# A change to a kernel

A Trainium2 kernel in Tile. Each change is traced through the code before it is run; then its result is given, and at the end why.

## The inputs

From the reference program:

~~~python
D_MODEL = 1024
BATCH = 1
SEQ = 2048
DEPTH = 2
GRID_W = 64
CTX_LEN = 256
HEAD_DIM = 64
MIX_WIDTH = D_MODEL
GROUP_WIDTH = MIX_WIDTH // 2
N_Q_HEADS = GROUP_WIDTH // HEAD_DIM
N_KV_HEADS = N_Q_HEADS // 4
KV_WIDTH = N_KV_HEADS * HEAD_DIM
HYENA_WIDTH = GROUP_WIDTH
HYENA_ORDER = 2
HYENA_SHORT_CONV = 3
HYENA_EMB = 33
HYENA_HIDDEN = 64
HYENA_DECAY_TARGET = 1e-2
HYENA_SHORT_DECAY_PCT = 0.3
HYENA_LONG_DECAY_PCT = 1.5
Q_BLOCK = 128
WINDOW = 128
NA_ROWS = 8
NA_COLS = 16
ROPE_THETA = 10000.0
EPS = 1e-6
NEG_INF = -1e30
N_EVEN = (DEPTH + 1) // 2
N_ODD = DEPTH // 2
EVEN_SPLITS = (GROUP_WIDTH, KV_WIDTH, KV_WIDTH, (HYENA_ORDER + 1) * HYENA_WIDTH, GROUP_WIDTH, HYENA_WIDTH)
ODD_SPLITS = (GROUP_WIDTH, KV_WIDTH, KV_WIDTH, GROUP_WIDTH, GROUP_WIDTH, GROUP_WIDTH, GROUP_WIDTH, GROUP_WIDTH)
IN_WIDTH = sum(EVEN_SPLITS)
kernel_name = "hybrid_flow_backbone"
_drawn_inputs = setup_inputs
def setup_inputs(seed: int = 0) -> dict:
    key = jax.random.key(seed)
    keys = iter(jax.random.split(key, 32))
    def nrm(shape, std):
        return std * jax.random.normal(next(keys), shape, jnp.float32)
    n_filter_out = HYENA_ORDER * 2 * HYENA_WIDTH
    n_hy_in = (HYENA_ORDER + 1) * HYENA_WIDTH
    return {
        'x': nrm((BATCH, SEQ, D_MODEL), 1.0),
        'c': nrm((BATCH, D_MODEL), 1.0),
        'ctx': nrm((BATCH, CTX_LEN, D_MODEL), 1.0),
        'c_ctx': nrm((D_MODEL,), 1.0),
        'norm_g': 1.0 + nrm((DEPTH, D_MODEL), 0.1),
        'w_ada': nrm((DEPTH, D_MODEL, 3 * D_MODEL), D_MODEL ** -0.5),
        'b_ada': nrm((DEPTH, 3 * D_MODEL), 0.01),
        'w_in': nrm((DEPTH, D_MODEL, IN_WIDTH), D_MODEL ** -0.5),
        'w_out': nrm((DEPTH, MIX_WIDTH, D_MODEL), MIX_WIDTH ** -0.5),
        'glob_q_norm': 1.0 + nrm((N_EVEN, HEAD_DIM), 0.1),
        'glob_k_norm': 1.0 + nrm((N_EVEN, HEAD_DIM), 0.1),
        'hy_conv_w': nrm((N_EVEN, HYENA_SHORT_CONV, n_hy_in), HYENA_SHORT_CONV ** -0.5),
        'hy_conv_b': nrm((N_EVEN, n_hy_in), 0.01),
        'hy_w1': nrm((N_EVEN, HYENA_EMB, HYENA_HIDDEN), HYENA_EMB ** -0.5),
        'hy_b1': nrm((N_EVEN, HYENA_HIDDEN), 0.01),
        'hy_w2': nrm((N_EVEN, HYENA_HIDDEN, HYENA_HIDDEN), HYENA_HIDDEN ** -0.5),
        'hy_b2': nrm((N_EVEN, HYENA_HIDDEN), 0.01),
        'hy_freq': 1.0 + nrm((N_EVEN, HYENA_HIDDEN), 0.1),
        'hy_w3': nrm((N_EVEN, HYENA_HIDDEN, n_filter_out), HYENA_HIDDEN ** -0.5),
        'hy_skip': nrm((N_EVEN, HYENA_ORDER, HYENA_WIDTH), 0.5),
        'win_q_norm': 1.0 + nrm((N_ODD, HEAD_DIM), 0.1),
        'win_k_norm': 1.0 + nrm((N_ODD, HEAD_DIM), 0.1),
        'win_sink': nrm((N_ODD, N_Q_HEADS), 0.5),
        'nat_q_norm': 1.0 + nrm((N_ODD, HEAD_DIM), 0.1),
        'nat_k_norm': 1.0 + nrm((N_ODD, HEAD_DIM), 0.1),
        'nat_rpb': nrm((N_ODD, N_Q_HEADS, 2 * NA_ROWS - 1, 2 * NA_COLS - 1), 0.1),
    }
def setup_inputs(seed=0):
    import zlib
    import numpy as np
    out = dict(_drawn_inputs(seed))
    spreads = {}
    factors = {'ctx': 8.0,
     'glob_q_norm': 8.0,
     'glob_k_norm': 8.0,
     'win_q_norm': 8.0,
     'win_k_norm': 21.414,
     'win_sink': 8.0,
     'nat_q_norm': 8.0,
     'nat_k_norm': 8.0,
     'nat_rpb': 200.0}
    for name, (base, spread) in spreads.items():
        noise = np.random.default_rng([zlib.crc32(name.encode()), seed]).standard_normal(out[name].shape)
        drawn = base * np.exp(spread * noise) if base else spread * noise
        out[name] = jnp.asarray(drawn.astype(out[name].dtype))
    for name, factor in factors.items():
        out[name] = (out[name] * factor).astype(out[name].dtype)
    return out
~~~

## The kernel

This version passes the check below. Parts that the changes do not touch are left out, as marked.

~~~python
import math
from contextlib import ExitStack
import numpy as np
import concourse.bass as bass
from concourse import mybir
from concourse.masks import make_identity
F32 = mybir.dt.float32
BF16 = mybir.dt.bfloat16
F32R = mybir.dt.float32r
AF = mybir.ActivationFunctionType
ALU = mybir.AluOpType
AX = mybir.AxisListType
PSUM = bass.MemoryType.PSUM
DRAM = bass.MemoryType.DRAM
P = 128
# ... lines 16 to 25 left out
def flow_kernel(tc, I, C, out):
    nc = tc.nc
    with ExitStack() as ctx:
        kern(ctx, tc, nc, I, C, out)
def kern(ctx, tc, nc, I, C, out):
    cp = ctx.enter_context(tc.tile_pool(name="cp", bufs=1))
    dr = ctx.enter_context(tc.tile_pool(name="dr", bufs=1, space=DRAM))
    V, S, G, T = nc.vector, nc.scalar, nc.gpsimd, nc.tensor
# ... lines 34 to 47 left out
    S.activation(th, cc, AF.Tanh, scale=0.5)
    V.scalar_tensor_tensor(out=th, in0=th, scalar=1.0, in1=cc, op0=ALU.add, op1=ALU.mult)
    for j in range(2):
        V.tensor_scalar(out=sil[:, :, j], in0=th[:, j, :], scalar1=0.5, scalar2=None, op0=ALU.mult)
# ... lines 52 to 72 left out
    def ada_mods(layer, sb, tag, nb, ps, tags, ngc, pa):
# ... lines 74 to 82 left out
        for cd in range(2):
            V.scalar_tensor_tensor(out=gs[:, 1, cd, :], in0=gs[:, 1, cd, :], scalar=1.0, in1=ngc, op0=ALU.add, op1=ALU.mult)
        mods[layer] = gs
    def ada_gates(layer, pa):
        modM[layer] = M = cp.tile([64, 512], F32, tag=f"modM{layer}", name=f"modM{layer}")
        S.copy(M, pa[0:64, :])
    def rsqrt(sb, y, v, w, tag, bufs=2):
        S.activation(y, v, AF.Sqrt)
        V.reciprocal(y, y)
        t = sb.tile([P, w], F32, tag=tag, name="rsq", bufs=bufs)[:y.shape[0], :y.shape[1]]
        V.tensor_tensor(out=t, in0=v, in1=y, op=ALU.mult)
        V.tensor_tensor(out=t, in0=t, in1=y, op=ALU.mult)
        V.tensor_scalar(out=t, in0=t, scalar1=-0.5, scalar2=1.5, op0=ALU.mult, op1=ALU.add)
        V.tensor_tensor(out=y, in0=y, in1=t, op=ALU.mult)
    def cmul(sb, Y, pX, pH, real0, nb=2):
        cmul_h(Y, cmul_x(sb, pX, nb), pH, real0)
    def cmul_x(sb, pX, nb):
        lo, hi = slice(0, 64), slice(64, P)
        X = sb.tile([P, 512], F32, tag="cmX", name="cmX", bufs=nb)
        A = sb.tile([P, 512], F32, tag="cmt", name="cmt", bufs=nb)
        S.copy(A, pX)
        S.copy(X[lo], pX[hi])
        S.copy(X[hi], pX[lo])
        return A, X
    def cmul_h(Y, AX_, pH, real0):
        lo, hi = slice(0, 64), slice(64, P)
        A, X = AX_
        V.tensor_tensor(out=A, in0=pH, in1=A, op=ALU.mult)
        V.tensor_tensor(out=X, in0=pH, in1=X, op=ALU.mult)
        V.tensor_tensor(out=Y[lo], in0=A[lo], in1=A[hi], op=ALU.subtract)
        V.tensor_tensor(out=Y[hi], in0=X[lo], in1=X[hi], op=ALU.add)
# ... lines 114 to 125 left out
    XA = dr.tile([2, 64, 64, 512], F32, tag="XA", name="XA")
    XC = dr.tile([2, 32, 2, 64, 512], F32, tag="XC", name="XC")
# ... lines 128 to 135 left out
    def qk_evac(sb, pst, ps, nh, tt, dst, rt, npt, r0):
# ... lines 137 to 140 left out
        V.tensor_reduce(out=ss[:, :nh], in_=sq[:, :n].rearrange("p (h d) -> p h d", d=64), axis=AX.X, op=ALU.add)
        V.tensor_scalar(out=ss[:, :nh], in0=ss[:, :nh], scalar1=1.0 / 64, scalar2=EPS, op0=ALU.mult, op1=ALU.add)
# ... lines 143 to 147 left out
        V.tensor_tensor(out=x3, in0=p3, in1=rs[:, :nh].unsqueeze(2).to_broadcast([P, nh, 64]), op=ALU.mult)
# ... lines 149 to 151 left out
        if rp is not None and tt < 16:
            G.tensor_tensor(out=x3, in0=x3, in1=gr.unsqueeze(1).to_broadcast([P, nh, 64]), op=ALU.mult)
            t2 = sb.tile([P, 512], F32, tag="t2", name=f"t2{tt}", bufs=1)
            xs = xn[:, :n].rearrange("p (h a b) -> p h a b", b=2, a=32)[:, :, :, ::-1]
            G.tensor_tensor(out=t2[:, :n].rearrange("p (h a b) -> p h a b", b=2, a=32), in0=xs,
                            in1=rp[:, 1, tt - r0, :].rearrange("p (a b) -> p a b", b=2).unsqueeze(1).to_broadcast([P, nh, 32, 2]), op=ALU.mult)
            V.tensor_tensor(out=q3, in0=x3, in1=rp[:, 0, tt - r0, :].unsqueeze(1).to_broadcast([P, nh, 64]), op=ALU.mult)
            G.tensor_tensor(out=qn[:, :n], in0=qn[:, :n], in1=t2[:, :n], op=ALU.add)
# ... lines 160 to 167 left out
        for b in range(2):
            pb = pt[64 * b:64 * b + 64, :np_, :]
            S.copy(tv[0:64, b, :np_, :], pb)
            V.tensor_tensor(out=tv[64:P, b, :np_, :], in0=pb, in1=tv[0:64, b, :np_, :].bitcast(F32), op=ALU.subtract)
        nc.sync.dma_start(dst.rearrange("h p t -> p h t"), tq[:, :nh, :].bitcast(F32))
    def mm3(*jobs):
        for kt in range(8):
            for ps, a, b in jobs:
# ... lines 176 to 181 left out
    def load_w(src, n):
        his, los = [], []
        slots = [r for r in rings for _ in range(r[2])]
        raw = rings[0][0] if raws[0] is None else raws[0]
        m = 512 // n
        for kt in range(0, 8, m):
# ... lines 188 to 193 left out
            S.copy(hi, w)
            G.tensor_tensor(out=lo, in0=w, in1=hi.bitcast(F32), op=ALU.subtract)
# ... lines 196 to 199 left out
    class Proj:
        def load_rope(self):
# ... lines 202 to 204 left out
            nc.sync.dma_start(self.rp[:, :, :n, :], C['rope'][:, :, t0:t0 + n, :])
        def __init__(self, layer, rg, hp, sb, lp, ps, npt, mms):
            self.layer, self.rg, self.hp, self.sb, self.lp, self.ps, self.npt = layer, rg, hp, sb, lp, ps, npt
            self.mms = [m for m in mms for _ in range(m[2])]
# ... lines 209 to 226 left out
        def stats(self, blk, xs):
# ... lines 228 to 232 left out
            V.tensor_scalar(out=ssq[:, :nt], in0=ssq[:, :nt], scalar1=1.0 / 1024, scalar2=EPS, op0=ALU.mult, op1=ALU.add)
# ... lines 234 to 237 left out
        def norm(self, blk, xs):
            gs, (cd, t0, n, j) = mods[self.layer], blk
            hi, lo = self.hT[j]
            for kt in range(8):
# ... lines 242 to 248 left out
                V.tensor_tensor(out=lo[:, kt, :], in0=h, in1=hi[:, kt, :].bitcast(F32), op=ALU.subtract)
        def blocks(self, cx):
            return [b for b in self.g if cx or not b[0]]
        def rows(self, f0, nf, cx, ev):
            wl = load_w(I['w_in'][self.layer][:, f0:f0 + nf], nf)
            todo = [(j, i * P, (16 if cd else t0 // P) + i) for cd, t0, n, j in self.blocks(cx) for i in range(n // P)]
            for k in range(0, len(todo), 1):
# ... lines 256 to 258 left out
                for ps, j, off, tt in out:
                    ev(ps, tt)
        def cols(self, f0, gate, dst, cx):
            sb = self.rg
            wl = load_w(I['w_in'][self.layer][:, f0:f0 + 512], 512)
            for cd, t0, n, j in self.blocks(cx):
                gt = 2048 if cd else t0
                for ft in range(4):
# ... lines 267 to 271 left out
                    if gate:
                        S.activation(o[:, :n], ps[:, :n], AF.Tanh, scale=0.5)
                        V.scalar_tensor_tensor(out=o[:, :n], in0=o[:, :n], scalar=1.0, in1=ps[:, :n], op0=ALU.add, op1=ALU.mult)
# ... lines 275 to 280 left out
        def ev_v(self, dst):
            def f(ps, tt):
                vt = self.rg.tile([P, 512], F32, tag="bo", name="vt", bufs=3)
                S.copy(vt, ps)
                nc.sync.dma_start(dst[tt], vt)
            return f
        def ev_kv(self, gain, dk, dv):
            gr = self.gain(gain)
            def f(ps, tt):
                qk_evac(self.sb, self.ps, ps[:, 0:128], 2, tt, dk[:, :, tt * P:(tt + 1) * P], (self.rp, gr), self.npt, self.r0)
                vt = self.sb.tile([P, P], F32, tag="vt", name="vt", bufs=2)
                S.copy(vt, ps[:, 128:256])
                nc.sync.dma_start(dv[tt], vt)
            return f
    def finish_y(sb, y, ft, t0, n, yT=yT, tags=("yhi", "ylo"), bufs=2, eng=None):
        hi = sb.tile([P, 512], F32R, tag=tags[0], name="yhi", bufs=bufs)
        lo = sb.tile([P, 512], F32R, tag=tags[1], name="ylo", bufs=bufs)
        S.copy(hi[:, :n], y)
        (eng or V).tensor_tensor(out=lo[:, :n], in0=y, in1=hi[:, :n].bitcast(F32), op=ALU.subtract)
# ... lines 300 to 302 left out
    def stack(dst, src):
        for i in range(2):
            S.copy(dst[i][half[i]], src[half[i]])
            V.tensor_tensor(out=dst[i][half[1 - i]], in0=src[half[i]], in1=dst[i][half[i]].bitcast(F32), op=ALU.subtract)
    SC = 7
    def scr(sb, nm):
        return sb.tile([P, 512], F32, tag="s", name=nm, bufs=SC)
    def sine(sb, dst, ps, b, fr, n):
        a = scr(sb, "sna")[:, :n]
        k = scr(sb, "snk")[:, :n]
        V.tensor_scalar(out=a, in0=ps, scalar1=b, scalar2=fr, op0=ALU.add, op1=ALU.mult)
        V.tensor_scalar(out=k, in0=a, scalar1=1.0 / PI2, scalar2=MAGIC, op0=ALU.mult, op1=ALU.add)
        V.tensor_scalar(out=k, in0=k, scalar1=MAGIC, scalar2=None, op0=ALU.subtract)
        for c in (PIA, PIB):
            V.scalar_tensor_tensor(out=a, in0=k, scalar=-c, in1=a, op0=ALU.mult, op1=ALU.add)
        V.tensor_scalar(out=a, in0=a, scalar1=3.1415925, scalar2=-3.1415925, op0=ALU.min, op1=ALU.max)
# ... lines 319 to 321 left out
    def filter_loads(sb, ztiles):
        zf, ld = {}, []
        D = dict(zf=zf)
        def add(nm, t, *pairs):
# ... lines 326 to 334 left out
        feats(256, C['zfc'], 0)
        t = new("w1", 33, 64)
        add("w1", t, (t, I['hy_w1'][0]))
        t = new("pc", P, 3)
        add("pc", t, *[(t[:, i:i + 1], twice(I[nm][0], 1, [[1, 1]])) for i, nm in enumerate(('hy_b1', 'hy_b2', 'hy_freq'))])
        t = new("w2", P, 64)
        add("w2", t, (t, twice(I['hy_w2'][0], 64, [[1, 64]])))
        for c in range(0, 2048, 512):
            feats(2048, C['zf'], c)
        t = new("dl", P, 512)
        add("dl", t, (t, bcast_rows(C['delta'][0], P)))
        t = new("dscc", P, 4)
        add("dscc", t, (t, C['dscc']))
# ... lines 348 to 354 left out
        add("dsc", t, (t, C['dsc']))
        D["dA"] = t = scr(sb, "dA")[:, 0:P]
        ld.append(lambda t=t: nc.sync.dma_start(t, C['dftAf']))
        return D, ld
    rc = [cp.tile([P, 2, 4], F32, tag=f"rc{i}", name=f"rc{i}") for i in range(2)]
    def filters(sb, ps, D):
# ... lines 361 to 363 left out
        def split(hi, lo, src):
            S.copy(hi, src)
            V.tensor_tensor(out=lo, in0=src, in1=hi.bitcast(F32), op=ALU.subtract)
# ... lines 367 to 371 left out
        hd, hc = new("hd", P, 2048, dt=F32), [new("st", P, 512, bufs=2 * 1)[:, 0:256] for _ in range(2)]
        diag = [[new(f"bd{i}{j}", P, 4, 2, 2, 32) for j in range(2)] for i in range(2)]
        for t in diag[0] + diag[1]:
            G.memset(t.bitcast(F32), 0.0)
# ... lines 376 to 392 left out
        def taps(nq, mm, dcol, behind, ctxt):
            acc = {}
            first = []
            wait = []
            for q in list(range(1, nq)) + [0]:
                dec = scr(sb, "dec")
                S.activation(dec, dl, AF.Exp, scale=dcol[:, q:q + 1])
                for o in range(2):
# ... lines 401 to 407 left out
                    if o not in acc:
                        acc[o] = sb.tile([P, 512], F32, tag=f"acc{o}", name=f"acc{o}")
                        V.tensor_copy(acc[o], sq)
                    else:
                        G.tensor_tensor(out=acc[o], in0=acc[o], in1=sq, op=ALU.add)
                    if not q:
                        first.append(tp)
# ... lines 415 to 420 left out
            for o in range(2):
                pt = ps.tile([P, 512], F32, tag="x", name="pss", bufs=3)
                for k in range(4):
                    T.matmul(pt[:, k:k + 1], acc[o][:, k * P:(k + 1) * P], ones[:, 0:1], start=True, stop=True)
                v = sb.tile([P, 4], F32, tag="ssv", name="ssv", bufs=2)
                V.tensor_scalar(out=v, in0=pt[:, 0:4], scalar1=EPS, scalar2=None, op0=ALU.add)
# ... lines 427 to 434 left out
                V.tensor_tensor(out=first[o][0:1, :], in0=first[o][0:1, :], in1=v, op=ALU.add)
                behind(o, 0, first[o])()
# ... lines 437 to 452 left out
        def emit_l(o, q, tp):
            st = [new("st", P, 512, bufs=2 * 1) for _ in range(2)]
            split(*st, tp)
            return lambda: stage_a(o, q, st)
        def stage_a(o, q, st):
            pA = ps.tile([P, 512], F32, tag="x", name="pA", bufs=3)
            for i, (x, y) in enumerate(three):
                T.matmul(pA, (dAh, dAl)[x], st[y], start=(i == 0), stop=(i == 2))
            ev = scr(sb, "fev")
            cnt[0] += 1
            if cnt[0] % 2:
                V.tensor_copy(ev, pA)
            else:
                S.copy(ev, pA)
            nc.sync.dma_start(fA[o, 2 * q:2 * q + 2].rearrange("j c d -> (j c) d"), ev)
# ... lines 468 to 479 left out
        V.tensor_scalar(out=w[:, 8:12, :], in0=w[:, 8:12, :], scalar1=0.5, scalar2=None, op0=ALU.mult)
        return w
    def sconv(u, k, n, t0, w, nat, prm):
# ... lines 483 to 486 left out
        V.scalar_tensor_tensor(out=prm, in0=nat(u[:, 0:n]), scalar=w[:, k, 0:1], in1=prm, op0=ALU.mult, op1=ALU.add)
        V.scalar_tensor_tensor(out=prm, in0=nat(u[:, 2:n + 2]), scalar=w[:, k, 2:3], in1=prm, op0=ALU.mult, op1=ALU.add)
    def quarters(dst, even, odd):
        V.tensor_tensor(out=dst[:, 0], in0=even[:, 0], in1=even[:, 1], op=ALU.add)
        V.tensor_tensor(out=dst[:, 1], in0=even[:, 0], in1=even[:, 1], op=ALU.subtract)
        return [[dst[:, 0]], [dst[:, 1]], [odd[:, 0], odd[:, 1]], [odd[:, 0], odd[:, 1]]]
    def ctx_hyena(sb, ps):
        w = conv_weights(1)
        zc = sb.tile([P, 3, 2, 512], F32, tag="zc", name="zc")
        for part in range(3):
# ... lines 497 to 502 left out
            for t in range(2):
# ... lines 504 to 506 left out
                S.copy(zc[:, part, t, :], pt.rearrange("p a b -> p (a b)"))
        src = zc[:, 0]
        for o in range(2):
# ... lines 510 to 513 left out
            V.tensor_tensor(out=even, in0=tpc[:, 0:2], in1=tpc[:, 2:4], op=ALU.add)
            odd = tpc[:, 0:2]
            V.tensor_tensor(out=odd, in0=odd, in1=tpc[:, 2:4], op=ALU.subtract)
            hs, xs = quarters(tpc[:, 2:4], even, odd), quarters(sb.tile([P, 2, 512], F32, tag="te", name="xe", bufs=1), src, src)
            for m in range(4):
                dF = sb.tile([P, 2, P], F32, tag="dF", name="dF", bufs=2)
                nc.sync.dma_start(dF, C['dftF'][:, :, m * P:(m + 1) * P])
# ... lines 521 to 527 left out
            zn = zc[:, 0]
            for t in range(2):
                dI = sb.tile([P, 4, P], F32, tag="dI", name="dI", bufs=2)
                nc.sync.dma_start(dI, C['dftI'][:, :, t * P:(t + 1) * P])
# ... lines 532 to 534 left out
                V.tensor_tensor(out=zn[:, t, :], in0=pY, in1=zc[:, o + 1, t, :], op=ALU.mult)
            src = zn
# ... lines 537 to 545 left out
    def first_stage(sb):
        dA = sb.tile([P, P], F32, tag="dA", name="dA")
        nc.sync.dma_start(dA, C['dftA'])
        hi = sb.tile([P, P], F32R, tag="dAh", name="dAh")
        lo = sb.tile([P, P], F32R, tag="dAl", name="dAl")
        S.copy(hi, dA)
        V.tensor_tensor(out=lo, in0=dA, in1=hi.bitcast(F32), op=ALU.subtract)
# ... lines 553 to 561 left out
    def latent_conv(sb, ps, pool2, ztile, etile):
        w = convw[0] = conv_weights(0)
        dA = first_stage(sb)[0]
        for part, ch in [(p, h) for p in range(2) for h in range(2)]:
            ucs = []
            for ct in (2 * ch, 2 * ch + 1):
                k = part * 4 + ct
                uc = sb.tile([P, 64, 32], F32, tag="uc", name="uc", bufs=4)
                for hf in range(2):
# ... lines 571 to 580 left out
                    for j in (0, 2):
                        V.scalar_tensor_tensor(out=prm, in0=v[j], scalar=w[:, k, j:j + 1], in1=prm, op0=ALU.mult, op1=ALU.add)
                ucs.append(uc.rearrange("p s n -> p (s n)"))
            cs = slice(256 * ch, 256 * ch + 256)
            for g in range(0, 16, 2):
# ... lines 586 to 592 left out
                if part == 1:
                    if g % 4 == 0:
                        zt = etile().rearrange("p (g c) -> p g c", c=256)
                    S.copy(zt[:, g % 4:g % 4 + 2, :], pt)
                    if g % 4:
                        nc.sync.dma_start(zD[g - 2:g + 2, :, cs].rearrange("g p c -> p g c"), zt)
                    continue
                zt = [ztile(g // 2 % 2).rearrange("p (g c) -> p g c", c=256) for _ in range(2)]
                stack(zt, pt)
                ev = etile().rearrange("p (h g c) -> p h g c", h=2, c=256)
                for h in range(2):
                    pA = ps.tile([P, 2, 256], F32, tag="x", name="hpA", bufs=3)
                    dA(pA, zt, h)
                    (S.copy if h else V.tensor_copy)(ev[:, h], pA)
                    nc.sync.dma_start(XA[0].rearrange("(g h j) r d -> h (j r) g d", h=2, j=2)[h, :, g:g + 2, cs], ev[:, h])
    def hyena_steps(sb, ps):
        dA = first_stage(sb)[1]
        dD = sb.tile([P, 64], F32, tag="hdD", name="hdD")
        nc.sync.dma_start(dD, C['dftD'])
        yb = sb.tile([P, 4, 2048], F32, tag="yb", name="yb")
# ... lines 613 to 632 stand in the diff
            if b == 3:
                G.memset(u[:, 513:514], 0.0)
            nc.sync.dma_start(u[:, lo - t0 + 1:hi - t0 + 1], u0[k, :, lo:hi])
            gt = sb.tile([P, 512], F32, tag="hz", name="hgt", bufs=2)
            nc.sync.dma_start(gt, g0[4 + ct, :, t0:t0 + 512])
            y = yb[:, ct, t0:t0 + 512]
            S.activation(y, u[:, 1:513], AF.Identity, bias=w[:, k, 3:4], scale=w[:, k, 1:2])
            for j in (0, 2):
                if j == 0:
                    V.scalar_tensor_tensor(out=y, in0=u[:, j:j + 512], scalar=w[:, k, j:j + 1], in1=y, op0=ALU.mult, op1=ALU.add)
                else:
                    t = sb.tile([P, 512], F32, tag="hzn", name="hx2", bufs=2)
                    S.activation(t, u[:, j:j + 512], AF.Copy, scale=w[:, k, j:j + 1])
                    G.tensor_tensor(out=y, in0=y, in1=t, op=ALU.add)
            G.tensor_tensor(out=y, in0=y, in1=gt, op=ALU.mult)
        def load_k(o, k2):
# ... lines 649 to 659 stand in the diff
            pC = bank("hpC")
# ... lines 661 to 667 stand in the diff
            D["X", o, k2] = cmul_x(sb, pX, 1)
        def forward_h(o, k2):
            pH = bank("hpH")
            T.matmul(pH, D["dB", o, k2 // 4][:, k2 % 4, :], D.pop(("in", o, k2))[1], start=True, stop=True)
            D["Y", o, k2] = Y = sb.tile([P, 512], F32, tag="hY", name="hY", bufs=3)
            cmul_h(Y, D.pop(("X", o, k2)), pH, k2 == 0)
            if o == 0 and k2 % 2:
                last_gate(*divmod(k2 // 2, 4))
        def load_g(o, g):
            if o == 0:
                xt = sb.tile([P, 512], F32, tag="hz", name="hx", bufs=2)
                nc.sync.dma_start(xt, zD[g])
                D["xt", g] = xt
# ... lines 681 to 687 stand in the diff
        def last(o, g):
            D["pD", o, g] = pD = bank("hpD")
            for h, di in enumerate(D.pop(("di", o, g))):
                T.matmul(pD[64 * h:64 * h + 64, :], dD, di, start=True, stop=True)
# ... lines 692 to 697 stand in the diff
        def after(o, g):
            zn = D.pop(("zn", o, g))
            if o == 0:
                stage_a(1, g, zn)
            else:
                pt = ps.tile([P, 4, P], F32, tag="h", name="hpt", bufs=HB)
                for ct in range(4):
                    T.transpose(pt[:, ct, :], zn[:, ct * P:(ct + 1) * P], ident)
                yv = yb.rearrange("p c (n g j) -> p g c j n", g=16, j=4)[:, g]
                V.tensor_tensor(out=yv, in0=pt.rearrange("p c (j n) -> p c j n", j=4), in1=yv, op=ALU.mult)
        def finish():
            for ct in range(4):
                for b in range(4):
                    finish_y(sb, yb[:, ct, b * 512:b * 512 + 512], 4 + ct, b * 512, 512, tags=("hev", "hev"), bufs=2, eng=(G, V)[(b + ct) % 2])
        steps = []
        for o in range(2):
            for k2 in range(32):
                early = [(lambda: None) if k2 < 2 else lambda o=o, k2=k2: inv(o, k2 - 2)]
# ... lines 716 to 727 stand in the diff
        K2 = [sb.tile([65, 2304], F32R, tag=f"K2{h}", name="K2") for h in range(2)]
        vt = sb.tile([P, 18, P], F32, tag="V", name="V")
        def load_k(h):
            G.memset(K2[h][64:65].bitcast(F32), 1.0)
            for s in range(2):
                nc.sync.dma_start(K1[h][64 * s:64 * s + 64].bitcast(F32), qk0[8 + h, 0:64, :])
            nc.sync.dma_start(K2[h][0:64].bitcast(F32), qk0[8 + h, 64:128, :])
        CH = [(c, min(512, 2304 - c)) for c in range(0, 2304, 512)]
        def load_q(qb, hp):
            q1 = sb.tile([P, 2, 512], F32R, tag="Q1", name="Q1", bufs=3)
            q2 = sb.tile([65, 2, 512], F32R, tag="Q2", name="Q2", bufs=3)
            src = qk0[2 * hp:2 * hp + 2, :, qb * 512:qb * 512 + 512].rearrange("h p t -> p h t")
            nc.sync.dma_start(q1.bitcast(F32), src)
            nc.sync.dma_start(q2[0:64].bitcast(F32), src[0:64])
            mx = sb.tile([P, 8, 5], F32, tag="mx", name="mx", bufs=3)
            return q1, q2, mx
        def max_unit(hp, q, i):
            q1, q2, mx = q
# ... lines 746 to 748 left out
            pm = ps.tile([P, 512], F32, tag="m", name="pm", bufs=2)
            T.matmul(pm[:, :n], q1[:, h, qt * P:(qt + 1) * P], K1[hp // 2][:, c0:c0 + n], start=True, stop=True)
            V.tensor_reduce(out=mx[:, u, c:c + 1], in_=pm[:, :n], axis=AX.X, op=ALU.max)
        def max_fin(q):
            q1, q2, mx = q
            nm = sb.tile([P, 8], F32, tag="nm", name="nm", bufs=2)
            V.tensor_reduce(out=nm, in_=mx, axis=AX.X, op=ALU.max, negate=True)
            pm = ps.tile([P, 512], F32, tag="m", name="pmt", bufs=2)
            T.transpose(pm[0:8, 0:P], nm, ident)
# ... lines 758 to 764 stand in the diff
        steps = [0]
        def max_step():
            u, k = divmod(steps[0], 41)
            if u >= 16:
                return
            steps[0] += 1
            if k == 0 and u:
                qs.append(load_q(*units[u]))
            if k < 40:
# ... lines 774 to 780 left out
                    nc.sync.dma_start(vt, v0.rearrange("t p d -> p t d"))
                    load_k(1)
        def scores(n, kt, h, pt):
            q1, q2, _ = qs[n]
            kv = units[n][1] // 2
            s = ps.tile([P, 512], F32, tag="s", name="pS", bufs=3)
            T.matmul(s, K1[kv][:, kt * P:(kt + 1) * P], q1[:, h, :], start=True, stop=False)
            T.matmul(s, K2[kv][:, kt * P:(kt + 1) * P], q2[:, h, :], start=False, stop=True)
            S.activation(pt[:, h, :], s, AF.Exp)
        def add(acc, kt, p):
# ... lines 791 to 801 stand in the diff
                T.matmul(po[64 * h:64 * h + 64, :], vt[:, kt, kv * 64:kv * 64 + 64], p[:, h, :], start=(kt == 0), stop=(kt == 17))
        def finish(n, yo, acc):
            qb, hp = units[n]
            gt = sb.tile([P, 512], F32, tag="agt", name="agt", bufs=1)
            nc.sync.dma_start(gt, g0[hp, :, qb * 512:qb * 512 + 512])
            pd = ps.tile([P, 512], F32, tag="m", name="pd", bufs=2)
# ... lines 808 to 814 stand in the diff
        batches = [(n, kt) for n in range(16) for kt in range(0, 18, 2)]
        nb = len(batches)
        acc, po, ended, last = {}, {}, {}, None
        total = 16 * 41
        def upto(b, share):
            due = min(total, int(41 + 14 + (b + share) * 41 / 9))
            while steps[0] < due:
                max_step()
        while steps[0] < 41:
            max_step()
        for b in range(nb + 3):
            first, early, late = hooks(b)
            for f in first:
                f()
            ptiles = []
            if b < nb:
                n, kt = batches[b]
                if kt == 0:
                    acc[n] = [None, None]
# ... lines 834 to 843 left out
            if last is not None:
# ... lines 845 to 849 left out
                if ks == 16:
                    yo = sb.tile([P, 512], F32, tag="yo", name="yo", bufs=2)
                    S.copy(yo, po.pop(m))
                    ended[b + 2] = m, yo
            if b in ended:
                m, yo = ended.pop(b)
                finish(m, yo, acc.pop(m)[1])
            for f in late:
                f()
            for i, p in enumerate(ptiles):
                add(acc[n], kt + i, p)
# ... lines 861 to 871 left out
    def gqa(A, load_q, k1, k2, vt, blocks, vblocks, mask, sink, G_, Y_):
        c0 = min(b[0] for b in blocks)
        nk = sum(b[2] for b in blocks)
        D = {}
        def scores(u):
            if u == 0:
                D["q"] = load_q()
                D["p"] = [A.p([P, 4, nk]) for _ in range(2)]
                D["den"] = A.sb.tile([P, 8], F32, tag="gden", name="gden", bufs=3)
                D["mx"] = A.sb.tile([P, 8], F32, tag="gmx", name="gmx", bufs=2)
            q1, q2 = D["q"]
            mx, den = D["mx"], D["den"]
            for g in (2 * u, 2 * u + 1):
                ss = [A.s("gs") for _ in range(2)]
# ... lines 886 to 888 left out
                for c, k0, n in blocks:
                    for kv in range(2):
                        r = slice(64 * kv, 64 * kv + 64)
                        T.matmul(ss[kv][:, c:c + n], q2[r, g, :], k2[r, k0:k0 + n], start=False, stop=True, skip_group_check=True)
                for kv in range(2):
# ... lines 894 to 897 left out
                    else:
                        V.tensor_tensor_reduce(out=p, in0=s, in1=mask, scale=1.0, scalar=sink[:, h:h + 1],
                                               op0=ALU.add, op1=ALU.min, accum_out=mx[:, h:h + 1])
                        S.activation(p, p, AF.Exp, bias=mx[:, h:h + 1], scale=-1.0, accum_out=den[:, h:h + 1])
            if sink is not None and u == 1:
                es = A.sb.tile([P, 8], F32, tag="ges", name="ges", bufs=2)
                V.tensor_tensor(out=es, in0=mx, in1=sink, op=ALU.subtract)
                S.activation(es, es, AF.Exp)
                V.tensor_tensor(out=den, in0=den, in1=es, op=ALU.add)
        def values():
            po = A.o("go")
            nv = len(vblocks)
            for i, kt in enumerate(vblocks):
                pT = []
                for kv in range(2):
# ... lines 913 to 916 left out
                    (V.tensor_copy if kv and i % 2 == 0 else S.copy)(t, pt)
# ... lines 918 to 926 left out
    def attn_norm(A, D):
        V.reciprocal(D["den"], D["den"])
        o = A.ao("ao")
        S.copy(o, D["po"])
        D["o"] = o
    def attn_out(A, D, order, parts):
        gt = A.gt("ggt")
        for sl, g, _ in parts:
# ... lines 935 to 939 left out
        V.scalar_tensor_tensor(out=gt, in0=pr, scalar=0.5, in1=gt, op0=ALU.mult, op1=ALU.mult)
        y = D["o"]
        G.tensor_tensor(out=y, in0=y, in1=gt, op=ALU.mult)
        hi, lo = A.hl("ahi", F32R), A.hl("alo", F32R)
        S.copy(hi, y)
        G.tensor_tensor(out=lo, in0=y, in1=hi.bitcast(F32), op=ALU.subtract)
        for sl, _, st in parts:
# ... lines 947 to 950 left out
    def ctx_attn(sb, ps):
        q1 = sb.tile([P, 8, 256], F32R, tag="q1", name="cq1")
        nc.sync.dma_start(q1.bitcast(F32), qk0[0:8, :, 2048:2304].rearrange("h p t -> p h t"))
        q2 = sb.tile([P, 4, 256], F32R, tag="q2", name="cq2")
        k1 = sb.tile([P, 2, 256], F32R, tag="k1", name="ck1")
        k2 = sb.tile([P, 256], F32R, tag="k2", name="ck2")
        for s in range(2):
            r = slice(64 * s, 64 * s + 64)
            nc.sync.dma_start(q2[r].bitcast(F32), qk0[4 * s:4 * s + 4, 0:64, 2048:2304].rearrange("h p t -> p h t"))
# ... lines 960 to 963 left out
        A = K()
        A.sb = sb
# ... lines 966 to 972 left out
        for t in range(2):
            tok = slice(2048 + t * P, 2048 + t * P + P)
            units += gqa(A, lambda t=t: (q1[:, :, t * P:(t + 1) * P], q2[:, :, t * P:(t + 1) * P]), k1, k2, vt, [(0, 0, 256)], [0, 1], None, None,
# ... lines 976 to 987 left out
    with stS as st:
        sb = st.enter_context(tc.tile_pool(name="s0", bufs=1, **L))
# ... lines 990 to 1015 left out
        with ExitStack() as s2:
# ... lines 1017 to 1019 left out
            def wt0(kt):
# ... lines 1021 to 1024 left out
                return [w0.tile([P, 512], F32R, tag=("whi", "wlo")[kt - 6], name="adaw", bufs=9).bitcast(F32) for _ in range(4)]
# ... lines 1026 to 1093 left out
    hy = stH.enter_context(tc.tile_pool(name="hy", bufs=1, **L))
    hyp = stH.enter_context(tc.tile_pool(name="hyp", bufs=1, space=PSUM, **L))
# ... lines 1096 to 1099 left out
    hsteps = hyena_steps(hy, hyp)
# ... lines 1101 to 1104 left out
    stR, stX, stT, stC, stA = (ExitStack() for _ in range(5))
# ... lines 1106 to 1114 left out
    def mm1(nm):
        slots = [m for m in mms for _ in range(m[2])]
# ... lines 1117 to 1120 left out
    def out_jobs(g, halves, xs=None, early=()):
# ... lines 1122 to 1126 left out
        def job(b, i, tt, mm):
# ... lines 1128 to 1161 left out
            V.tensor_tensor(out=x, in0=x, in1=t, op=ALU.add)
# ... lines 1163 to 1171 left out
    def window_keys():
        wm = aw.tile([P, 1152], F32, tag="wm", name="wm")
        nc.sync.dma_start(wm, C['wmask'])
        sk = aw.tile([P, 8], F32, tag="sk", name="sk")
        nc.sync.dma_start(sk, bcast_rows(I['win_sink'][0], P))
        V.tensor_scalar(out=sk, in0=sk, scalar1=-1.0, scalar2=None, op0=ALU.mult)
        wk1 = aw.tile([P, 2, 2304], F32R, tag="wk1", name="wk1")
        wk2 = aw.tile([P, 2304], F32R, tag="wk2", name="wk2")
        wvt = aw.tile([P, 18, P], F32, tag="wv", name="wv")
        for s in range(2):
            r = slice(64 * s, 64 * s + 64)
            nc.sync.dma_start(wk1[r].bitcast(F32), qk1[8:10, 0:64].rearrange("h p t -> p h t"))
            nc.sync.dma_start(wk2[r].bitcast(F32), qk1[8 + s, 64:P])
        nc.sync.dma_start(wvt, v1w.rearrange("t p d -> p t d"))
        return wm, sk, wk1, wk2, wvt
    xs = []
    jobs = out_jobs(0, (0, 1), xs) + out_jobs(1, (1,))
# ... lines 1189 to 1199 stand in the diff
    HB, PB = 2, 4
    with tc.manual_schedule(engines={mybir.EngineType.PE}):
        glob_attn(ga, gap, hooks)
    for j in jobs:
        j(lambda nm: O0["ps"].tile([P, 512], F32, tag="s2", name=nm, bufs=2))
    rg, xo = O0["rg"], O0["xo"]
    pl = K()
    pl.lp = xo
    pl.junk = xo, "lnj"
# ... lines 1209 to 1244 left out
    with ExitStack() as st:
        sb = st.enter_context(tc.tile_pool(name="at1", bufs=1, **Rt))
        ps = st.enter_context(tc.tile_pool(name="ats1", bufs=1, space=PSUM, **Rt))
        A = K()
        A.sb = sb
# ... lines 1250 to 1265 left out
        A.pT, A.pN, A.ao, A.gt, A.hl, A.q2 = small("whia", 4), small("wloa", 4), small("bo", 3), small("wraw", WR), small("whib", 4), small("wlob", 4)
        def window(qt):
            tok = slice(qt * P, qt * P + P)
            def load_q():
                q1 = aw.tile([P, 8, P], F32R, tag="wq1", name="wq1", bufs=2)
                nc.sync.dma_start(q1.bitcast(F32), qk1[0:8, :, tok].rearrange("h p t -> p h t"))
                q2 = A.q2("wq2", F32R)
                for s in range(2):
                    nc.sync.dma_start(q2[64 * s:64 * s + 64].bitcast(F32), qk1[4 * s:4 * s + 4, 0:64, tok].rearrange("h p t -> p h t"))
                return q1, q2
# ... lines 1276 to 1281 left out
        nc.sync.dma_start(nm, C['nmask'])
        def nat_head(hp):
            tbs = []
            for h in range(2):
                tb = sb.tile([P, 27, 64], F32, tag="tb", name="tb", bufs=2)
                V.memset(tb[:, 23:27, :], 0.0)
                for lo, hi, segs in ((0, 13, ((-6, 0, 13),)), (13, 23, ((7, 13, 1), (-4, 14, 9)))):
# ... lines 1289 to 1294 left out
                    G.tensor_tensor(out=tb[:, lo:hi, :], in0=nm[:, lo * 64:hi * 64].rearrange("p (e k) -> p e k", k=64), in1=raw[:, :, ::-1], op=ALU.subtract)
# ... lines 1296 to 1308 left out
        def nat_block(hp, qb):
            D = {}
            def scores(j):
                if j == 0:
# ... lines 1313 to 1317 left out
                    q2 = A.q2("nq2", F32R).rearrange("p a b -> p (a b)")
                    for h in range(2):
                        nc.sync.dma_start(q2[64 * h:64 * h + 64].bitcast(F32), qk1[10 + 2 * hp + h, 0:64, tk])
                    D["q"] = q1, q2
                    D["den"] = sb.tile([P, 8], F32, tag="nden", name="nden", bufs=3)
                tbs, k1, k2, vt = heads[hp]
                q1, q2 = D["q"]
# ... lines 1325 to 1327 left out
                elif r >= 28:
# ... lines 1329 to 1334 left out
                ss = [A.s("ns") for _ in range(2)]
# ... lines 1336 to 1340 left out
                for c, kk, n in cols:
                    for h in range(2):
                        rw = slice(64 * h, 64 * h + 64)
                        T.matmul(ss[h][:, c:c + n], q2[rw, qs], k2[rw, kk:kk + n], start=False, stop=True, skip_group_check=True)
                for h in range(2):
# ... lines 1346 to 1349 left out
                    if nl == 576:
                        V.tensor_tensor_reduce(out=p, in0=s[:, c0:1024], in1=tbs[h][:, tcol:tcol + 832], scale=1.0, scalar=1e30,
                                               op0=ALU.add, op1=ALU.min, accum_out=mx[:, 1:2])
                        S.activation(p, p, AF.Exp, bias=mx[:, 1:2], scale=-1.0, accum_out=dn)
                    else:
                        V.tensor_reduce(out=mx[:, 0:1], in_=s[:, 768:1024], axis=AX.X, op=ALU.min)
                        V.tensor_tensor_reduce(out=p[:, :nl], in0=s[:, c0:768], in1=tbs[h][:, tcol:tcol + nl], scale=1.0, scalar=mx[:, 0:1],
                                               op0=ALU.add, op1=ALU.min, accum_out=mx[:, 1:2])
                        S.activation(p[:, nl:nl + 256], s[:, 768:1024], AF.Exp, bias=mx[:, 1:2], scale=-1.0, accum_out=mx[:, 2:3])
                        S.activation(p[:, :nl], p[:, :nl], AF.Exp, bias=mx[:, 1:2], scale=-1.0, accum_out=mx[:, 3:4])
                        V.tensor_tensor(out=dn, in0=mx[:, 2:3], in1=mx[:, 3:4], op=ALU.add)
                    D[u] = (p, [(i * P, min(P, nl - i * P), kr // 2 + i) for i in range((nl + P - 1) // P)] + [(nl, P, 16), (nl + P, P, 17)])
            def values(j):
# ... lines 1363 to 1365 left out
                for i0 in range(0, len(kts), 4):
# ... lines 1367 to 1370 left out
                    for h in range(2):
# ... lines 1372 to 1376 left out
                        (V.tensor_copy if h == 1 else S.copy)(pT[:, a:b, :], pt[:, a:b, :])
# ... lines 1378 to 1413 left out
    with ExitStack() as st:
        ps = st.enter_context(tc.tile_pool(name="ops1", bufs=1, space=PSUM, **Rt))
        sb, gl, wl = O["sb"], O["gl"], O["w"]
        rings[:] = [(rg, "a", 4), (rg, "b", 4)]
        wl.append(load_w(I['w_out'][1][:, 512:1024], 512))
        for tt in range(16):
# ... lines 1420 to 1424 left out
            for b in range(2):
# ... lines 1426 to 1430 left out
                V.tensor_tensor(out=xt[:, c], in0=xt[:, c], in1=t, op=ALU.add)
# ... lines 1432 to 1442 left out
def make_consts():
    C = {}
# ... lines 1445 to 1451 left out
    C['rope'] = np.stack([cx, sx], 0).astype(np.float32).reshape(2, 16, 128, 64).transpose(2, 0, 1, 3).copy()
    q, j, n1 = np.meshgrid(np.arange(32), np.arange(2), np.arange(32), indexing='ij')
    m = (64 * n1 + 2 * q + j).reshape(-1)
    C['zf'] = np.stack([hyena_feats(2048, m), hyena_feats(2048, 2048 - m)], 1).copy()
    m = np.arange(256)
    C['zfc'] = np.stack([hyena_feats(256, m), hyena_feats(256, 256 - m)], 1).copy()
    lo, hi = math.log(1e-2) / 1.5, math.log(1e-2) / 0.3
    C['delta'] = np.abs(np.linspace(lo, hi, 512, dtype=np.float32))[None, :].copy()
# ... lines 1460 to 1467 left out
    C['dsc'] = dscale(2048, nn)
    nn = 128 * np.arange(4)[None, :] + p[:, None]
    C['dscc'] = dscale(256, nn)
    def compA(n1):
        W = np.zeros((len(n1), 64))
        for k2 in range(32):
# ... lines 1474 to 1477 left out
    A = np.zeros((2, 2, 32, 2, 64))
# ... lines 1479 to 1481 left out
    C['dftA'] = A.reshape(128, 128).astype(np.float32)
    C['dftAf'] = np.kron(np.eye(2), compA(np.arange(64))).astype(np.float32)
    n2 = np.arange(64)
# ... lines 1485 to 1488 left out
    for k2 in range(1, 32):
        ph = 2 * np.pi * np.outer(n2, k2 + 64 * k1) / N
# ... lines 1491 to 1498 left out
    pa = 2 * np.pi * np.outer(n2, ka) / N
    pb = 2 * np.pi * np.outer(n2, kb) / N
    B[0, :64, :32], B[0, 64:, 32:64] = np.cos(pa), np.cos(pb)
    B[0, :64, 64:96], B[0, 64:, 96:128] = -np.sin(pa), -np.sin(pb)
    B[0, :64, 64] = np.cos(np.pi * n2)
# ... lines 1504 to 1506 left out
    Cc[0, 64, :64] = np.cos(np.pi * n2)
# ... lines 1508 to 1510 left out
    C['dftB'] = B.transpose(1, 0, 2).astype(np.float32).copy()
    C['dftC'] = Cc.transpose(1, 0, 2).astype(np.float32).copy()
    Dm = np.zeros((64, 32))
    n1 = np.arange(32)
    for k2 in range(32):
# ... lines 1516 to 1518 left out
    D = np.zeros((2, 64, 2, 32))
    for jj in range(2):
        D[jj, :, jj, :] = Dm
    C['dftD'] = D.reshape(128, 64).astype(np.float32)
# ... lines 1523 to 1530 left out
    C['wmask'] = Wm
# ... lines 1532 to 1534 left out
    nm = np.broadcast_to(cm[None, :, None, :], (2, 64, 23, 64)).copy()
    nm[1, :, 14] = -1e30
    nm[0, :, 22] = -1e30
    C['nmask'] = -nm.reshape(128, 23 * 64).astype(np.float32)
# ... lines 1539 to 1545 left out
    C['dftF'] = F.reshape(2, 128, 512).transpose(1, 0, 2).astype(np.float32).copy()
    I = np.zeros((4, 2, 64, 256))
# ... lines 1548 to 1551 left out
    C['dftI'] = (I / 512).reshape(4, 128, 256).transpose(1, 0, 2).astype(np.float32).copy()
    return C
# ... lines 1554 to 1557 left out
def kernel(**inputs):
# ... lines 1559 to 1562 left out
    arrays, I, C = {}, {}, {}
    for name in _INS:
        a = np.ascontiguousarray(inputs[name])
        arrays[f"in_{name}_dram"] = a
        I[name] = nc.dram_tensor(f"in_{name}_dram", a.shape, mybir.dt.from_np(a.dtype), kind="ExternalInput").ap()
    for name, a in make_consts().items():
        arrays[f"in_{name}_const"] = a
        C[name] = nc.dram_tensor(f"in_{name}_const", a.shape, mybir.dt.from_np(a.dtype), kind="ExternalInput").ap()
    out = nc.dram_tensor("out_0_dram", (1, 2048, 1024), F32, kind="ExternalOutput").ap()
    with tile.TileContext(nc, schedule_with_timeline_sim=True) as tc:
        flow_kernel(tc, I, C, out)
    r = run_bass_kernel_spmd(nc, [arrays], core_ids=[0])
    return r.results[0]["out_0_dram"]
~~~

## The check

Each version is built for the chip and then run in the instruction-level simulator with its race detector on. The run must end, and the outputs must be finite and agree with the reference within bounds. A version can fail by a data race, a semaphore race, a deadlock, NaN or inf, wrong values, a read of memory that it has not written, or a refusal by the build. The simulator fills memory that was never written with NaN and refuses most reads of bytes that still belong to an earlier tile. Tile gives a tile its slot at its first write; tiles of one tag take their slots in the order in which the code first writes them, while other ready work may be reordered; a deadlock over slots is found when the kernel is built.

## Change 1, to the kernel above

~~~diff
--- before.py
+++ after.py
@@ -613,20 +613,17 @@
         D = {}
         def bank(nm):
             return ps.tile([P, 512], F32, tag="h", name=nm, bufs=HB)
-        def stage_a(o, g, z):
-            zt = [sb.tile([P, 512], F32R, tag="hst", name="hst", bufs=2) for _ in range(2)]
-            S.copy(zt[0], z)
-            V.tensor_tensor(out=zt[1], in0=z, in1=zt[0].bitcast(F32), op=ALU.subtract)
+        def stage_a(o, g, zt):
             pA = [bank("hpA") for _ in range(2)]
             dA(pA, zt)
             for h in range(2):
                 ev = sb.tile([P, 512], F32, tag="hev", name="hev", bufs=2)
                 S.copy(ev, pA[h])
                 n2 = 4 * g + 2 * h
-                nc.scalar.dma_start(XA[o, n2:n2 + 2].rearrange("j c d -> (j c) d"), ev)
+                nc.gpsimd.dma_start(XA[o, n2:n2 + 2].rearrange("j c d -> (j c) d"), ev)
         def last_gate(ct, b):
             w, k, t0 = convw[0], 8 + ct, 512 * b
-            u = sb.tile([P, 514], F32, tag="hdi", name="hu", bufs=4)
+            u = sb.tile([P, 514], F32, tag="hu", name="hu", bufs=2)
             lo, hi = max(t0 - 1, 0), min(t0 + 513, 2048)
             if b == 0:
                 G.memset(u[:, 0:1], 0.0)
@@ -649,11 +646,12 @@
             if k2 % 4 == 0:
                 D["dB", o, k2 // 4] = dB = sb.tile([P, 4, P], F32, tag="hdB", name="hdB", bufs=2)
                 nc.sync.dma_start(dB, C['dftB'][:, k2:k2 + 4, :])
+            if k2 % 4 == 1:
                 D["dC", o, k2 // 4] = dC = sb.tile([P, 4, P], F32, tag="hdC", name="hdC", bufs=2)
-                nc.sync.dma_start(dC, C['dftC'][:, k2:k2 + 4, :])
-            xb = sb.tile([P, 512], F32, tag="hxb", name="hxb", bufs=3)
+                nc.sync.dma_start(dC, C['dftC'][:, k2 - 1:k2 + 3, :])
+            xb = sb.tile([P, 512], F32, tag="hxb", name="hxb", bufs=4)
             nc.sync.dma_start(xb, XA[o, :, 2 * k2:2 * k2 + 2, :].rearrange("n r c -> r n c"))
-            fb = sb.tile([P, 512], F32, tag="hfb", name="hfb", bufs=3)
+            fb = sb.tile([P, 512], F32, tag="hfb", name="hfb", bufs=4)
             nc.sync.dma_start(fb, fA[o, :, 2 * k2:2 * k2 + 2, :].rearrange("n r c -> r n c"))
             D["in", o, k2] = xb, fb
         def inv(o, k2):
@@ -661,7 +659,7 @@
             T.matmul(pC, D["dC", o, k2 // 4][:, k2 % 4, :], D.pop(("Y", o, k2)), start=True, stop=True)
             ev = sb.tile([P, 512], F32, tag="hev", name="hevc", bufs=2)
             S.copy(ev, pC)
-            nc.scalar.dma_start(XC[o, k2].rearrange("r n c -> (r n) c"), ev)
+            nc.gpsimd.dma_start(XC[o, k2].rearrange("r n c -> (r n) c"), ev)
         def forward_x(o, k2):
             pX = bank("hpX")
             T.matmul(pX, D["dB", o, k2 // 4][:, k2 % 4, :], D["in", o, k2][0], start=True, stop=True)
@@ -681,7 +679,7 @@
             dis = []
             for h in range(2):
                 n2 = 4 * g + 2 * h
-                di = sb.tile([P, 514], F32, tag="hdi", name="hdi", bufs=4)[:, :512]
+                di = sb.tile([P, 512], F32, tag=("hxb", "hfb")[h], name="hdi", bufs=4)
                 nc.sync.dma_start(di, XC[o, :, :, n2:n2 + 2, :].rearrange("k r n c -> n (k r) c"))
                 dis.append(di)
             D["di", o, g] = dis
@@ -692,6 +690,10 @@
             zn = sb.tile([P, 512], F32, tag="hzn", name="hzn", bufs=2)
             if o == 0:
                 V.tensor_tensor(out=zn, in0=pD, in1=D.pop(("xt", g)), op=ALU.mult)
+                zt = [sb.tile([P, 512], F32R, tag="hst", name="hst", bufs=2) for _ in range(2)]
+                S.copy(zt[0], zn)
+                V.tensor_tensor(out=zt[1], in0=zn, in1=zt[0].bitcast(F32), op=ALU.subtract)
+                zn = zt
             else:
                 (S.copy if g % 2 else V.tensor_copy)(zn, pD)
             D["zn", o, g] = zn
@@ -716,12 +718,12 @@
                 early += [lambda o=o, k2=k2: forward_x(o, k2), lambda o=o, k2=k2: forward_h(o, k2)]
                 steps.append([[lambda o=o, k2=k2: load_k(o, k2)], early, []])
             steps.append([[], [lambda o=o: inv(o, 30), lambda: None, lambda o=o: inv(o, 31)], []])
-            steps += [[[], [], []], [[], [], []]]
+            steps += [[[], [], []] for _ in range(3)]
             for g in range(16):
                 early = [] if g == 0 else [lambda o=o, g=g: after(o, g - 1)]
                 steps.append([[lambda o=o, g=g: load_g(o, g)], early, [lambda o=o, g=g: last(o, g)]])
             steps.append([[], [lambda o=o: after(o, 15)], []])
-            steps += [[[], [finish], []]] if o else [[[], [], []], [[], [], []]]
+            steps += [[[], [finish], []]] if o else [[[], [], []] for _ in range(3)]
         return steps
     def glob_attn(sb, ps, hooks):
         K1 = [sb.tile([P, 2304], F32R, tag=f"K1{h}", name="K1") for h in range(2)]
@@ -758,7 +760,7 @@
             mr = sb.tile([8, P], F32R, tag="mr", name="mr", bufs=2)
             V.tensor_copy(mr, pm[0:8, 0:P])
             for h in range(2):
-                nc.sync.dma_start(q2[64:65, h, :].bitcast(F32), mr[4 * h:4 * h + 4, :].bitcast(F32))
+                nc.gpsimd.dma_start(q2[64:65, h, :].bitcast(F32), mr[4 * h:4 * h + 4, :].bitcast(F32))
         units = [(qb, hp) for qb in range(4) for hp in range(4)]
         qs = [load_q(*units[0])]
         load_k(0)
@@ -791,11 +793,14 @@
             e = int(kt % 6 != 0)
             if acc[e] is None:
                 acc[e] = sb.tile([P, 2, 512], F32, tag=f"pacc{e}", name=f"pacc{e}", bufs=1 + e)
-                (G if e else V).tensor_copy(acc[e], p)
+                for h in range(2):
+                    (G if e else V).tensor_copy(acc[e][:, h], p[:, h])
             else:
-                (G if e else V).tensor_tensor(out=acc[e], in0=acc[e], in1=p, op=ALU.add)
+                for h in range(2):
+                    (G if e else V).tensor_tensor(out=acc[e][:, h], in0=acc[e][:, h], in1=p[:, h], op=ALU.add)
             if kt == 17:
-                G.tensor_tensor(out=acc[1], in0=acc[0], in1=acc[1], op=ALU.add)
+                for h in range(2):
+                    G.tensor_tensor(out=acc[1][:, h], in0=acc[0][:, h], in1=acc[1][:, h], op=ALU.add)
         def values(n, kt, p, po):
             kv = units[n][1] // 2
             for h in range(2):
@@ -808,7 +813,8 @@
             for h in range(2):
                 T.matmul(pd[64 * h:64 * h + 64, :], ones[:, 0:64], acc[:, h, :], start=True, stop=True)
             rec = sb.tile([P, 512], F32, tag="rec", name="rec", bufs=1)
-            V.reciprocal(rec, pd)
+            for i in range(0, 512, 128):
+                V.reciprocal(rec[:, i:i + 128], pd[:, i:i + 128])
             V.tensor_tensor(out=rec, in0=rec, in1=gt, op=ALU.mult)
             V.scalar_tensor_tensor(out=yo, in0=yo, scalar=0.5, in1=rec, op0=ALU.mult, op1=ALU.mult)
             finish_y(sb, yo, hp, qb * 512, 512, bufs=1)
@@ -1189,11 +1195,11 @@
     NH = len(hsteps)
     def hooks(b):
         if b < NH:
-            first = [f for s in (hsteps[:3] if b == 0 else hsteps[b + 2:b + 3]) for f in s[0]]
+            first = [f for s in (hsteps[:4] if b == 0 else hsteps[b + 3:b + 4]) for f in s[0]]
             return first, hsteps[b][1], hsteps[b][2]
         if b == NH:
             out_pools()
-        elif b >= NH + 3 and jobs:
+        elif b >= NH + 10 and jobs:
             j = jobs.pop(0)
             return [], [lambda: j(lambda nm: O0["ps"].tile([P, 512], F32, tag="s2", name=nm, bufs=2))], []
         return [], [], []
~~~

### Trace

1. The hunks in order.
 - `stage_a`: takes ready pairs `zt`, and its XA store moves to the Pool queue.
 - `last_gate`: `u` leaves tag `hdi` for `hu`, two slots.
 - `load_k`: `dC` is loaded at `k2 % 4 == 1`; `hxb` and `hfb` go from 3 to 4 slots.
 - `inv`: the XC store moves to the Pool queue.
 - `load_g`: `di` uses tags `hxb`/`hfb`.
 - `last`: makes the `hst` pair when `o == 0`.
 - Step list: three empty steps instead of two, in two places.
 - `max_fin`: the row DMA into `q2` moves to the Pool queue.
 - `add`: split per `h`. `finish`: reciprocal in four pieces.
 - `hooks`: loads run three steps ahead; jobs start at `NH + 10`.

2. Step indices by hand. For o=0, k2 steps are 0..31, the tail `inv` step is 32, 33..35 are empty, g steps are 36..51, `after(0,15)` is 52, and 53..55 are empty. For o=1, k2 steps are 56..87, the tail is 88, 89..91 are empty, g steps are 92..107, `after` is 108 and `finish` 109. So NH is 110. The batch count is nb = 16*9 = 144, with 147 trips, so all steps run. Batch 0 calls loads of steps 0..3, batch 1 that of step 4; none is skipped or doubled.

3. Are DRAM reads still traced after their writes? `load_g(0,0)`, step 36, is called in `first` at batch 33; `inv(0,31)` writes `XC[0,31]` in batch 32. The first `load_k(1,0)`, step 56, is called at batch 53; `after(0,15)` writes the last of `XA[1]` in batch 52. For o=1, `load_g(1,0)` is step 92, called at 89, after step 88. The third empty step is what keeps this with the longer lead. XA and XC are tiles of pool `dr`, so RAW edges form and the Pool-issued stores carry completion waits.

4. `hxb` and `hfb` slots. At batch b the load is for step b+3; steps b, b+1 and b+2 hold three slots, and the fourth was read by `forward_x`/`forward_h` of b-1. For `di`, g+3 takes the slot of g-1, whose reader `last(o,g-1)` ran late in the batch before. At the change of phase, `di(0)` at batch 33 follows `xb(28..31)` and takes the slot of 28, read in batch 28. At o=1, `xb(0)` at batch 53 takes that of `di(12)`, read long before. Each tag gets exactly one `di` per g, so four slots suffice. The shape [P,512] F32 matches both tags.

5. `dC` slots and names. Block m is written under `D["dC", o, k2 // 4]` at k2 = 4m+1, slice `k2 - 1:k2 + 3` = 4m..4m+3. The first read is `inv(4m)` at step 4m+2; the load is called at batch 4m-2, or batch 0 for m=0. Block m+2 is called at batch 4m+6; block m's last reader `inv(4m+3)` is at step 4m+5. The last block, k2=29, covers 28..31. `dB` block m+2 is called at batch 4m+5, after the last reader at step 4m+3. Both close.

6. Tag `hz` kept two slots while the lead grew: does `xt` deadlock? `xt = sb.tile([P, 512], F32, tag="hz", name="hx", bufs=2)` for g+3 is written in code at batch g's `first`, while `xt(g+1)` and `xt(g+2)` are unread. So its DMA must wait for the multiply in `last(0,g+1)`, one batch later in code. What does that multiply need? `pD` from `di(g+1)`, `xt(g+1)`, and a `hzn` slot. The `di` loads are in other tags and already have slots; `xt(g+1)` comes before `xt(g+3)` in the tag. Nothing in `last(g+1)` depends on `xt(g+3)`.

7. Could the cycle close through the sync queue, where `load_q` or the `agt` load comes behind the waiting `xt` in code? PE order is fixed by `manual_schedule`, and `max_unit` of a fresh `q` may stand before `last(g+1)`. But only PE is under manual order; the sync DMAs are scheduled by readiness, with other ready work free to go ahead of a write without a slot. The earlier lead of two had the same shape: `xt(g+2)` in `first` needed the late `last(g)` of the same batch, with that batch's scores and max steps between. The added distance is one batch, and the wait remains on earlier-indexed work. The cost is time, as far as the printed lines show. The hgt users of `hz` end at step 31, before `xt(0)`.

8. `hst` pair: `last(0,g)` writes two slots late in batch g; `after(0,g)` calls `stage_a(1, g, zn)` early in the next batch, and `dA(pA, zt)` reads both before `last(0,g+1)` writes anew. For g=15, `after` at step 52 reads it. `zn = zt` is only bound when `o == 0`, and `after` takes the tensor form only for o=1. The writes stay S copy and V subtract into F32R, both from SBUF.

9. `hu`: two slots of 514 columns. For b=0, column 0 is memset and DMA fills 1..513; for b=3, column 513 is memset and DMA fills 0..512; middle blocks fill all 514. No column is unread-before-written. Space per partition: `hdi` 4*2056 = 8224 bytes go; `hu` 4112 plus two more 2048 slots add 8208. That is 16 bytes less before rounding.

10. Pool-issued DMAs. All four sides are F32 or bitcast to F32, so there is no cast; none touches PSUM. The `q2[64:65, h, :]` store moves 4×128 values to one row, the same pair of patterns as before, a few descriptors. `ev` and `mr` slots are held until the DMA completes by tile tracking. The Trainium skill warns that Pool descriptor generation is held up by VectorE's 2-port modes; that is delay only.

11. `add` split. For kt=17, e = int(5 != 0) = 1, so `p` is added to `acc[1]` and then `acc[0]` per half. Kt 0, 6 and 12 go to V. `pacc0` has one slot; the next n's copy waits for both half sums. In-place sums use identical patterns. All operands are SBUF, as Pool requires; in each partition the same core writes and reads.

12. Reciprocal: i = 0, 128, 256, 384 cover 512 columns of `rec` before the multiply. `pd` is one PSUM input, complete after two matmuls into disjoint quadrants.

13. Jobs: from b = 120, up to 27 run inside; the remainder run in `for j in jobs`, with the same pools. At b == 110 `out_pools()` follows `finish` at 109. The body of `out_pools` is left out.

14. Weighing: no fault is established. The riskiest new access is `xt(g+3)` in two `hz` slots; it closes with `D.pop(("xt", g))` in `last`, which needs only earlier tiles. What remains is a slot or queue deadlock in hidden scheduling. The forecast is a pass.

Verdict before the run: it passes the check (chance of passing: 84 in 100).

### Result

The version passed the check. It also gave the right result on a Trainium2 chip.

## Why change 1 passed

A near version produced NaN or inf:

~~~text
NonfiniteError: XC_87 has 4096 nan elements, 6.25%
~~~

From that version to this one:

~~~diff
--- before.py
+++ after.py
@@ -719,10 +719,10 @@
                 steps.append([[lambda o=o, k2=k2: load_k(o, k2)], early, []])
             steps.append([[], [lambda o=o: inv(o, 30), lambda: None, lambda o=o: inv(o, 31)], []])
-            steps += [[[], [], []], [[], [], []]]
+            steps += [[[], [], []] for _ in range(3)]
             for g in range(16):
                 early = [] if g == 0 else [lambda o=o, g=g: after(o, g - 1)]
                 steps.append([[lambda o=o, g=g: load_g(o, g)], early, [lambda o=o, g=g: last(o, g)]])
             steps.append([[], [lambda o=o: after(o, 15)], []])
-            steps += [[[], [finish], []]] if o else [[[], [], []], [[], [], []]]
+            steps += [[[], [finish], []]] if o else [[[], [], []] for _ in range(3)]
         return steps
     def glob_attn(sb, ps, hooks):
~~~

The likeliest break is the longer load lead. `hooks` now takes `hsteps[b + 3:b + 4]`, and its `first` loads are issued before that batch's `early` work. A load that reads XC or XA must therefore come after the batch holding the last store to the part it reads. `steps += [[[], [], []] for _ in range(3)]` does this: `load_g(0, 0)` is step 36, called at batch 33, while `inv(o, 31)` runs at batch 32.

In the near version, with two empty steps, `load_g(0, 0)` is step 35 and is called at batch 32, before `inv(0, 30)` and `inv(0, 31)`. The rule, from the Tile model, is that a dependency follows the order in which code records accesses, so a read recorded before the write gets no wait on it.

The message fits exactly. One `di` reads 2·64·512 = 65536 elements of `XC[o, :, :, n2:n2 + 2, :]`; two missing k2 values make 2·2·2·512 = 4096, which is 6.25%. The message names XC_87 but not the load; the pair is likely.

The second `range(3)` does the same for XA: with two, `load_k(1, 0)` would be called at batch 51, ahead of `after(0, 15)`; that consequence is not run separately. In the kernel before the change, two empty steps sufficed for a lead of two.

The trace in hindsight. Step 3 decided it: "The third empty step is what keeps this with the longer lead", and its batches 33 against 32 and 53 against 52 recount correctly. Step 10 is false: "All four sides are F32" miscounts, since three moved DMAs have six sides, all F32 or bitcast to F32; its conclusion that there is no cast stands. Step 14 ranks the two `hz` slots as riskiest; there the step 6 reasoning stands, though `xt(g)` is unread at that point as well. The pass settles the doubt of steps 6, 7 and 14 about a slot or queue deadlock; step 7 leaned on scheduler freedom. Step 13 rested on the left-out body of `out_pools`.

To carry over. When a change lengthens the lead of loads in a hand-written step list, recount for each DRAM scratch tensor that each load's batch is later than the batch of the last store to the part it reads, since Tile makes no wait for a write recorded after the read.
